# A change to a kernel

A Trainium2 kernel in raw Bass. Each change is traced through the code before it is run; then its result is given, and at the end why.

## The inputs

From the reference program:

~~~python
D_MODEL = 1024
BATCH = 1
SEQ = 512
DEPTH = 1
GRID_W = 64
CTX_LEN = 256
D_MIX = D_MODEL
RET_HEADS = 4
RET_WIDTH = D_MIX // 2
RET_DK = RET_WIDTH // RET_HEADS
RET_DV = RET_WIDTH // RET_HEADS
GLA_HEADS = 4
GLA_WIDTH = D_MIX - RET_WIDTH
GLA_DV = GLA_WIDTH // GLA_HEADS
GLA_DK = GLA_DV // 2
GLA_RANK = 16
GLA_GATE_NORM = 16.0
CHUNK = 64
ROPE_BASE = 10000.0
N_KEYS = 128
N_EXPERTS = N_KEYS * N_KEYS
PEER_HEADS = 8
PEER_TOPK = 16
PEER_DQ = 256
PEER_BLOCK = 128
N_MOD = 6
EPS = 1e-6
IN_SIZES = (RET_WIDTH, RET_WIDTH, RET_WIDTH, RET_WIDTH,
            GLA_HEADS * GLA_DK, GLA_HEADS * GLA_DK, GLA_WIDTH, GLA_WIDTH,
            GLA_RANK, GLA_RANK)
IN_COLS = sum(IN_SIZES)
F32 = jnp.float32
PLE_DIM = 256
D_MIX_2 = D_MODEL
CONV_WIDTH = D_MIX_2 // 2
CONV_HEADS = 8
POOL_WIDTH = D_MIX_2 - CONV_WIDTH
POOL_WINDOWS = (2, 4, 8, 16)
POOL_GROUP = POOL_WIDTH // len(POOL_WINDOWS)
IN_PROJ_WIDTH = 3 * CONV_WIDTH + POOL_WIDTH
CONV_K = 3
PEER_QDIM = 256
def setup_inputs(seed=0):
    out = dict(first_inputs(seed))
    for name, value in second_inputs(seed + 1).items():
        if name != "x":
            out[name + "_2"] = value
    return out
def setup_inputs(seed=0):
    import zlib
    import numpy as np
    out = dict(_drawn_inputs(seed))
    spreads = {}
    factors = {'norm1_w': 2.829,
     'gla_gk_bias_f': 3.721,
     'gla_gk_bias_b': 3.542,
     'g_ple_2': 7.811,
     'norm2_w': 2.708}
    for name, (base, spread) in spreads.items():
        noise = np.random.default_rng([zlib.crc32(name.encode()), seed]).standard_normal(out[name].shape)
        drawn = base * np.exp(spread * noise) if base else spread * noise
        out[name] = __import__('jax').numpy.asarray(drawn.astype(out[name].dtype))
    for name, factor in factors.items():
        out[name] = (out[name] * factor).astype(out[name].dtype)
    return out
~~~

## The kernel

This version passes the check below. Parts that the changes do not touch are left out, as marked.

~~~python
import numpy as np
from contextlib import ExitStack
import concourse.bass as bass
from concourse import mybir
P = 128
F32 = mybir.dt.float32
U32 = mybir.dt.uint32
ALU = mybir.AluOpType
ACT = mybir.ActivationFunctionType
AX_X = mybir.AxisListType.X
D = 1024
KT = D // P
L = 512
TT = L // P
# ... lines 15 to 25 left out
CW = 512
RING = 3
FWD, BWD = 0, 1
PH = 8
TOPK = 16
# ... lines 31 to 37 stand in the diff
TILE_ROWS = PH * TOPK
QUADS = P // 32
ALL_HEADS = 2 * N_HEADS
ALL_ROWS = 2 * N_ROWS
# ... lines 42 to 65 left out
    VEC_AT[_name] = sum(r for n, r in VEC[:len(VEC_AT)])
N_VEC = sum(r for _, r in VEC)
W_RQ, W_RK, W_RV, W_RG, W_GQK, W_GV, W_GG, W_LR = 0, 512, 1024, 1536, 2048, 2560, 3072, 3584
CHUNKS = [(("w_mod", 0), 0), (("w_mod", CW), 1), (("w_mod", CW * 2), 2), (("w_mod", CW * 3), 3), (("w_in", W_RK), 0),
# ... lines 70 to 76 stand in the diff
CHUNK_LAST_JOB.update({("w_mod", CW * i): ("mod", i) for i in range(4)})
SUMMED_CHUNKS = (6, 7, 8, 9, 4, 5, 10, 11)
SUM_AREA = (0, 1, 2, 3, 0, 1, 0, 1)
SUM_JOB = {6: ("modT", 6), 7: ("modT", 7), 8: ("modT", 8), 9: ("modT", 9),
           4: ("g1", 0), 5: ("g1", 1), 10: ("g2", 0), 11: ("g2", 1)}
def slot_of(i):
    return (4, 5, 6, 7, 0, 1)[i % 6] if i < OPENING else (i - OPENING + 2) % SLOTS
# ... lines 84 to 93 left out
def part_dot(n, part):
    return search_start(n) + (2 * part // 3 if n in TIGHT else part)
# ... lines 96 to 114 left out
def chunk_number(name, col=0):
    return [c for c, _ in CHUNKS].index((name, col))
def place_of(n):
    return CHUNKS[n][1]
def loads_of(n):
    return sum(place == place_of(n) for _, place in CHUNKS[:n + 1])
def chunk_before(n):
    return max((m for m in range(n) if place_of(m) == place_of(n)), default=None)
# ... lines 123 to 146 left out
        counts[g] = np.clip(t + w // 2, 0, L) - np.clip(t - w // 2, 0, L)
    return c, (1.0 / counts).astype(np.float32)
STATS = ([("n1", t) for t in range(TT)]
         + [("nf", 0), ("nf", 1), ("gm", 0), ("gm", 1), ("nf", 2), ("gm", 2), ("gf", 0), ("nf", 3), ("gm", 3)]
# ... lines 151 to 159 stand in the diff
        self.bank, self.before, self.turn, self.last_in = [], [], 0, {}
    def add(self, name, who, bank=None):
        if bank is None:
            bank, self.turn = self.turn, (self.turn + 1) % 8
        self.bank.append(bank)
        self.before.append(self.last_in.get(bank))
        self.last_in[bank] = len(self.names)
        self.names.append(name)
        self.who.append(who)
        self.total[who] += 1
        self.rank.append(self.total[who])
    def number(self, *name):
        return self.names.index(name)
    def upto(self, n):
        return {w: sum(x == w for x in self.who[:n]) for w in "AD"}
def plan_jobs():
    jobs = PsumJobs()
    def tile(name, t, banks=(None, None), engines="AD"):
        for half, (who, bank) in enumerate(zip(engines, banks)):
            jobs.add(("nt", name, t, half), who, bank)
# ... lines 180 to 242 left out
            jobs.add(("go", c, odd), "A")
    for t in range(TT):
        jobs.add(("gg", t), "A")
    for k in range(KT):
# ... lines 247 to 256 stand in the diff
        tile("gm", t, (6, 7))
    for j in range(4):
        jobs.add(("cc", j), "A", 4 + 2 * (j % 2))
        jobs.add(("cv", j), "D", 5 + 2 * (j % 2))
# ... lines 261 to 303 left out
def build(nc, a, consts, inv_counts, out):
    jobs = plan_jobs()
    with ExitStack() as ctx:
# ... lines 307 to 312 left out
        ring = sb("ring", [P, RING * KT * CW])
# ... lines 314 to 327 left out
        banks = ctx.enter_context(nc.psum_tensor("banks", [P, 8 * 512], F32))
        psum = [banks[:, 512 * i:512 * (i + 1)] for i in range(8)]
# ... lines 330 to 344 left out
        def chunk(n):
            place = place_of(n)
            if place < RING:
                return at(ring, place * KT * CW, KT, CW)
            return at(scr, (4096, 10240)[place - RING], KT, CW)
# ... lines 350 to 377 left out
        yT = hT
# ... lines 379 to 438 left out
        chunk_in = [sem(f"chunk_in{i}") for i in range(PLACES)]
# ... lines 440 to 472 left out
        def full(eng, *name):
            n = jobs.number(*name)
            eng.wait_ge(bank_ready, n + 1)
            return psum[jobs.bank[n]]
        def empty(eng, *name):
            n = jobs.number(*name)
            eng.wait_ge(emptied[jobs.who[n]], jobs.rank[n])
        def all_empty(eng, *last):
            for w, n in jobs.upto(jobs.number(*last) + 1).items():
                eng.wait_ge(emptied[w], n)
        def col_of(k):
            return (k % QUADS) * 4 + k // QUADS
        def chunk_read(eng, n):
            name, col = CHUNKS[n][0]
            if (name, col) in CHUNK_LAST_JOB:
                full(eng, *CHUNK_LAST_JOB[name, col])
            else:
                eng.wait_ge(mod_sum, SUMMED_CHUNKS.index(col // CW) + 1)
        def chunk_here(eng, n):
            eng.wait_ge(chunk_in[place_of(n)], 16 * loads_of(n))
            return chunk(n)
        program = ctx.enter_context(nc.Block())
        @program.sync
        def _(sp):
            wide = {"w_mod": a["w_mod"][0], "w_in": a["w_in"][0], "w_out": a["w_out"][0]}
            def load_chunk(name, c0):
# ... lines 499 to 501 left out
                sp.dma_start(chunk(n), wide[name].rearrange("(k p) n -> p k n", p=P)[:, :, c0:c0 + CW]
                             ).then_inc(chunk_in[place_of(n)], 16)
# ... lines 504 to 506 left out
            for c in range(4):
                load_chunk("w_mod", CW * c)
            load_chunk("w_in", W_RK)
# ... lines 510 to 512 left out
            load_chunk("w_mod", CW * 6)
            sp.dma_start(const[:, N_FIRST:], consts[:, N_FIRST:]).then_inc(const_in, 16)
            load_chunk("w_in", W_RQ)
            load_chunk("w_mod", CW * 7)
            load_chunk("w_in", W_RV)
            sp.dma_start(row_a[:, :], a["b_mod"][0, 2 * D:3 * D].partition_broadcast(P)).then_inc(row_a_in, 16)
            sp.wait_ge(gap_zeroed, 2)
            for d in (FWD, BWD):
                sp.dma_start(w_lr[:, :, 32 * d:32 * d + RANK],
                             a["w_in"][0].rearrange("(k p) n -> p k n", p=P)[:, :, W_LR + RANK * d:W_LR + RANK * (d + 1)]
# ... lines 523 to 528 left out
            for c in (8, 9, 4, 5, 10, 11):
                load_chunk("w_mod", CW * c)
            load_chunk("w_in", W_GQK)
            full(sp, "modT", 9)
            sp.dma_start(row_b[:, :], a["b_mod"][0, 5 * D:6 * D].partition_broadcast(P)).then_inc(row_b_in, 16)
            load_chunk("w_in", W_RG)
            load_chunk("w_in", W_GV)
            load_chunk("w_out", 0)
            load_chunk("w_in", W_GG)
            load_chunk("w_out", CW)
            w_q_rows = a["peer_w_q"][0].rearrange("(k p) n -> p k n", p=P)
            def load_block(i, w, part):
                sp.dma_start(block[i], w[:, :, part * CW:(part + 1) * CW]).then_inc(block_in[i], 16)
            full(sp, "go", TT - 1, 1)
            load_block(0, w_q_rows, 0)
            sp.dma_start(kT, a["peer_keys"]).then_inc(keys_in, 16)
            load_block(1, w_q_rows, 1)
# ... lines 546 to 552 stand in the diff
            w_q_2_rows = a["w_q_2"][0].rearrange("(k p) n -> p k n", p=P)
            CB, CC, CV, PU = range(4)
            for i, part in enumerate((CC, PU, CV)):
                sp.wait_ge(q_done, N_HEADS - PH + 2 * i + 2)
                load_block(i, w_in_2_rows, part)
# ... lines 558 to 599 left out
        def _(pool):
# ... lines 601 to 614 left out
                    nc.gpsimd.memset(u_pad[i][:, 0:PAD], 0.0).then_inc(pads_zeroed, 1)
            for i in range(ALL_ROWS):
                n, k, slot = i // TOPK, i % TOPK, slot_of(i)
                if k == 0:
# ... lines 619 to 626 stand in the diff
                                             ).then_inc(row_in[slot], 16)
                if i == N_ROWS - 120:
                    zero_pads()
        @program.tensor
        def _(pe):
            state_pe = {"job": 0}
            def opened(*name):
                n = jobs.number(*name)
                if jobs.before[n] is not None:
                    empty(pe, *jobs.names[jobs.before[n]])
                return psum[jobs.bank[n]]
            def begin(*name):
                n = state_pe["job"]
                assert jobs.names[n] == name, (jobs.names[n], name)
                state_pe["job"] += 1
                return opened(*name)
            def mm(o, lhsT, rhs, i, n):
                return nc.tensor.matmul(o, lhsT, rhs, start=(i == 0), stop=(i == n - 1))
            def use_chunk(name, c0):
                return chunk_here(pe, chunk_number(name, c0))
            def tile_rows(name, t):
                i = DIAGS.index((name, t))
                pe.wait_ge(t_diag, i + 1)
                for half in range(2):
                    o = begin("nt", name, t, half)
                    for k in range(4):
                        c0 = (4 * half + k) * P
                        last = mm(o[:, k * P:(k + 1) * P], X[:, t, c0:c0 + P], tile_diag[:, i % 3, :], 0, 1)
                    last.then_inc(bank_ready, 1)
            def to_rows(names, src, w, tiles):
                for name, t in zip(names, range(tiles)):
                    o = begin(*name)
                    for k in range(KT):
                        last = mm(o[:, :], src[:, k, t * P:(t + 1) * P], w[:, k, :], k, KT)
                    last.then_inc(bank_ready, 1)
            def to_cols(names, src, w, n, ready=None):
                for j, name in enumerate(names):
                    o = begin(*name)
                    for k in range(KT):
                        if ready is not None and j == 0:
                            empty(pe, *ready, k)
                        last = mm(o[:, 0:n], w[:, k, j * P:(j + 1) * P], src[:, k, :], k, KT)
                    last.then_inc(bank_ready, 1)
            pe.wait_ge(ident_in, 16)
            def modulation(c):
                w = use_chunk("w_mod", CW * c)
                o = begin("mod", c)
# ... lines 674 to 679 left out
            def modulation_cols(c):
                o = begin("modT", c)
                empty(pe, "mod", c)
                for j in range(4):
                    last = mm(o[:, 2 * j:2 * j + 2], mod_rows[:, c % 2, j * P:(j + 1) * P], e32[:, 0:2], 0, 1)
# ... lines 685 to 689 left out
            def summed_cols(c):
                o, w = begin("modT", c), summed_chunk(c)
                for j in range(4):
                    last = mm(o[:, j:j + 1], w[:, j * P:(j + 1) * P], tri(TRI_ONES)[:, 0:1], 0, 1)
                last.then_inc(bank_ready, 1)
            def gate_row(name, n, c):
                o = begin(name, n)
                mm(o[:, :], tri(TRI_ONES), summed_chunk(c), 0, 1).then_inc(bank_ready, 1)
            def turned(name, k, src, tiles):
                o = begin(*name)
# ... lines 700 to 742 left out
            for h in range(HEADS):
                for j in range(TT + TC):
                    o = begin("rs", h, j)
                    keys = rkT[:, h, j * P:(j + 1) * P] if j < TT else rkTc[:, h, (j - TT) * P:(j - TT + 1) * P]
                    mm(o[:, :], keys, rqT[:, h, :], 0, 1).then_inc(bank_ready, 1)
# ... lines 748 to 768 left out
            for t in range(TT + TC):
                o = begin("la", t)
                mm(o[:, :], lrT[:, t * P:(t + 1) * P], gk_up, 0, 1).then_inc(bank_ready, 1)
# ... lines 772 to 784 left out
            for p in range(PAIRS):
                for d in (FWD, BWD):
# ... lines 787 to 825 left out
                    for s in range(TT - 1):
                        o = begin("up", p, d, s)
                        c = s if d == FWD else TT - 1 - s
                        mm(o[:, 0:256], kdT[:, i, c, :], gv[:, c, p * 256:(p + 1) * 256], 0, 1).then_inc(bank_ready, 1)
# ... lines 830 to 873 left out
            def project(name, t, w, halves=(0, 1)):
                for n in halves:
                    o = begin(name, t, n)
                    for k in range(KT):
                        last = mm(o[:, :], yT[:, k, t * P:(t + 1) * P], w[n][:, k, :], k, KT)
                    last.then_inc(bank_ready, 1)
# ... lines 880 to 886 left out
            def scores_q(n):
# ... lines 888 to 898 left out
                for half in range(2):
                    c0 = (2 * (h % 2) + half) * P
                    for k in range(KT):
                        last = mm(q[:, half * P:(half + 1) * P], block[i][:, k, c0:c0 + P], hT[:, k, tokens], k, KT)
                last.then_inc(q_done, 1)
            def scores_s(n):
                h = n % PH
                s = psum[4 + n % 2][:, 2 * P:4 * P]
# ... lines 907 to 911 left out
                for half in range(2):
                    last = mm(s[:, half * P:(half + 1) * P], peer_qT[:, n % 2, half, :], kT[:, 2 * h + half, :], 0, 1)
# ... lines 914 to 918 left out
            def move_idx(n):
                pe.wait_ge(idx_expanded, n + 1)
                to_quads(psum[4 + n % 2][:, 0:TOPK], idx_x).then_inc(idx_moved, 1)
            def move_gate(n):
                pe.wait_ge(gate_expanded, n + 1)
                to_quads(psum[4 + n % 2][:, TOPK:2 * TOPK], gate_x).then_inc(gate_moved, 1)
            def add_pair(p):
# ... lines 926 to 929 left out
                for i in (2 * p, 2 * p + 1):
                    g = i % QUADS
                    pe.wait_ge(spread_set, i + 1)
                    for c in range(2):
                        last = nc.tensor.matmul(psum[2 + c][32 * g:32 * g + 32, :], spread[:, i % 8, :],
                                                rows[slot_of(i)][:, D + c * CW:D + (c + 1) * CW],
                                                start=(at_tile < 2), stop=(at_tile >= TILE_PAIRS - 2))
                    last.then_inc(summed, 1)
            def next_quads(it, g):
                if g == 0:
                    name, t = ("n1", 3) if it < TT else (("gf", 0) if it == TT else ("gf", 3))
# ... lines 941 to 955 left out
            def sums(first, last, beside):
# ... lines 957 to 960 left out
                for p in range(first, last):
# ... lines 962 to 974 left out
                    if p in move_at:
                        move_idx(move_at[p])
                        move_gate(move_at[p])
# ... lines 978 to 987 stand in the diff
                add_pair(2 * batch)
                add_pair(2 * batch + 1)
            def start_first():
                w = [use_chunk("w_out", CW * n) for n in range(2)]
# ... lines 992 to 1003 stand in the diff
                pe.wait_ge(idx_packed, 1)
                move_gate(0)
# ... lines 1006 to 1026 stand in the diff
                return last
            def early_cols(name, j, i, loads):
                pe.wait_ge(block_in[i], 16 * loads)
                o = begin(name, j)
# ... lines 1031 to 1038 left out
            def early_pool():
                pe.wait_ge(pool_w_in, 16)
                for g in range(4):
                    o = begin("py", g)
                    pe.wait_ge(pooled, g + 1)
                    mm(o[:, 0:EARLY], pool_w[:, g, :], mix[:, 4 + g, 0:EARLY], 0, 1).then_inc(bank_ready, 1)
            def rows_after(it, name, t):
                pe.wait_ge(xq_set, 3 * it + 3)
                tile_rows(name, t)
            def late_cols(name, i, loads):
                pe.wait_ge(block_in[i], 16 * loads)
                o = begin(name)
# ... lines 1051 to 1057 left out
            def late_gates():
                pe.wait_ge(block_in[2], 16 * 6)
                for n in range(2):
                    o = begin("cbL", n)
# ... lines 1062 to 1064 left out
            def late_pools():
                pe.wait_ge(late_pooled, 1)
                for n in range(2):
                    o = begin("pyL", n)
                    for g in (2 * n, 2 * n + 1):
                        last = mm(o[:, (g % 2) * LATE:(g % 2 + 1) * LATE], pool_w[:, g, :], yT[:, 4 + g, EARLY:L], 0, 1)
                    last.then_inc(bank_ready, 1)
            def project_2(t, n):
# ... lines 1073 to 1081 left out
                project("wo2", t, block, (n,))
# ... lines 1083 to 1085 left out
            def gate(t, n):
# ... lines 1087 to 1090 left out
                o = begin("gate", t, n)
                for k in range(KT):
                    last = mm(o[:, :], hT[:, k, t * P:(t + 1) * P], w_ple[:, k, n * CW:(n + 1) * CW], k, KT)
                last.then_inc(bank_ready, 1)
            def products(t):
# ... lines 1096 to 1099 left out
                for n in range(2):
                    o = begin("pp", t, n)
                    for k in range(2):
                        last = mm(o[:, :], pT[:, k, t * P:(t + 1) * P], w_proj[:, k, n * CW:(n + 1) * CW], k, 2)
                    last.then_inc(bank_ready, 1)
# ... lines 1105 to 1112 stand in the diff
                      257: next_project_2, 259: lambda: project_2(1, 1), 262: lambda: tile_rows("gm", 3),
                      264: first_late_cols, 266: lambda: late_cols("cvL", 2, 5), 269: lambda: late_cols("puL", 3, 4),
                      271: late_gates, 277: late_pools, 279: lambda: tile_rows("gf", 1),
                      282: lambda: project_2(2, 0), 285: lambda: project_2(2, 1), 288: lambda: project_2(3, 0),
                      291: lambda: project_2(3, 1), 295: lambda: tile_rows("gf", 2), 300: lambda: tile_rows("gf", 3),
                      395: lambda: rows_after(TT + 2, "gp", 0), 399: lambda: tile_rows("gp", 1),
# ... lines 1119 to 1127 stand in the diff
                beside[201 + 4 * j] = lambda j=j: early_cols("cv", j, 2, 2)
                beside[215 + 2 * j] = lambda j=j: early_cols("pu", j, 1, 2)
                beside[223 + 2 * j] = lambda j=j: early_cols("cb", j, 2, 3)
            sums(8, N_PAIRS, beside)
            tile_rows("gp", TT - 1)
# ... lines 1133 to 1136 left out
        def _(act):
# ... lines 1138 to 1154 left out
            def tile_root(name, t):
                act.wait_ge(t_mean, STATS.index((name, t)) + 1)
                nc.scalar.activation(tstat[:, 2, t:t + 1], tstat[:, 1, t:t + 1], ACT.Sqrt).then_inc(t_root, 1)
            def tile_out(name, t, gains, shifts):
                for half in range(2):
                    if jobs.who[jobs.number("nt", name, t, half)] == "A":
                        o = full(act, "nt", name, t, half)
                        for j in range(4):
                            k = 4 * half + j
                            ins = nc.scalar.activation(hT[:, k, t * P:(t + 1) * P], o[:, j * P:(j + 1) * P], ACT.Identity,
                                                       bias=shifts(k), scale=gains(k))
                        ins.then_inc(emptied["A"], 1)
            def added(name, t):
                empty(act, name, t, 1)
# ... lines 1169 to 1243 left out
            for part in (slice(0, TT), slice(TT, TT + TC)):
                nc.scalar.activation(la_tmp[:, part, :], la_tmp[:, part, :], ACT.Ln, bias=1.0).then_inc(la_ln, 1)
# ... lines 1246 to 1285 left out
            for k in range(0, KT, 2):
                copy_out(yT[:, k, :], "yT", k).then_inc(emptied["A"], 1)
            def softmax_exp(n):
                act.wait_ge(topped, n + 1)
                nc.scalar.activation(exp_s, top2, ACT.Exp, bias=neg_max, accum_out=exp_sum).then_inc(exp_done, 1)
            def q_out(n):
                act.wait_ge(q_done, n + 1)
                nc.scalar.activation(peer_qT[:, n % 2, :, :].rearrange("p a b -> p (a b)"), psum[4 + n % 2][:, 0:2 * P],
                                     ACT.Copy).then_inc(q_copied, 1)
            def s_out(n):
# ... lines 1296 to 1298 left out
                nc.scalar.activation(score[:, n % 2, :, :].rearrange("p a b -> p (a b)"), psum[4 + n % 2][:, 2 * P:4 * P],
                                     ACT.Copy).then_inc(s_copied, 1)
            def quads_out(it, g, bank):
# ... lines 1302 to 1304 left out
                nc.scalar.activation(xq[g], banks[:, CW * bank:CW * bank + D], ACT.Copy).then_inc(xq_set, 1)
# ... lines 1306 to 1324 left out
            def pairs(first, last, beside):
                query_at = {query_out_pair(n): n for n in range(4, ALL_HEADS)}
                score_at = {score_out_pair(n): n for n in range(3, ALL_HEADS)}
                exp_at = {exp_pair(n): n for n in range(3, ALL_HEADS)}
                for p in range(first, last):
                    it = (p + 2) // TILE_PAIRS
                    spread_pair(p)
                    if p == TILE_PAIRS * it - 2 and it < ALL_TILES:
                        quads_out(it, 0, 6)
                    if p == TILE_PAIRS * it - 1 and it < ALL_TILES:
                        quads_out(it, 1, 6)
                        quads_out(it, 2, 6)
                    if p % 2 == 1 and p + 1 < N_PAIRS:
                        gated_e32((p + 1) // 2)
                    if p in query_at:
                        q_out(query_at[p])
                    if p in exp_at:
                        softmax_exp(exp_at[p])
                    if p in score_at:
                        s_out(score_at[p])
                    if p in beside:
                        beside[p]()
            def start_first():
                added("wo", 0)
                tile_square("n1", 0)
                tile_root("n1", 0)
                tile_out("n1", 0, in_gain, in_shift)
                empty(act, "nt", "n1", 0, 0)
                empty(act, "nt", "n1", 0, 1)
                q_out(0)
                s_out(0)
                softmax_exp(0)
                quads_out(0, 0, 0)
                quads_out(0, 1, 2)
                quads_out(0, 2, 2)
                gated_e32(0)
# ... lines 1361 to 1372 stand in the diff
                act.wait_ge(*ready)
                for t in tiles:
                    tile_square(name, t)
                for t in tiles:
                    tile_root(name, t)
# ... lines 1378 to 1387 left out
            def pool_rows(g):
                copy_out(yT[:, 4 + g, 0:EARLY], "py", g, scale=col("pool_scale_2", g)).then_inc(emptied["A"], 1)
            in_gain, in_shift = (lambda k: gain[:, 2, k:k + 1]), (lambda k: mod[:, 3 * KT + k, 0:1])
            def square_of(name, t, *ready):
# ... lines 1392 to 1398 stand in the diff
                    square_of(name, t, ready[0], ready[1] + t)
            def roots(name, tiles):
                for t in tiles:
                    tile_root(name, t)
            def late_rows():
                for n in range(2):
                    o = full(act, "pyL", n)
                    for g in (2 * n, 2 * n + 1):
                        last = nc.scalar.activation(yT[:, 4 + g, EARLY:L], o[:, (g % 2) * LATE:(g % 2 + 1) * LATE], ACT.Copy,
# ... lines 1408 to 1421 left out
            def gated(t):
                added("pp", t)
                tile_square("fin", t)
                tile_root("fin", t)
            ffn_gain = lambda k: col("g_ffn_2", k)
            def gated_square(t):
                added("pp", t)
                tile_square("fin", t)
            beside = {133: lambda: two_squares("nf", (x_added, 2)), 135: lambda: roots("nf", (0, 1)),
                      139: lambda: two_squares("gm", (x_new, 1)), 141: lambda: roots("gm", (0, 1)),
                      145: lambda: tile_out("gm", 0, mix_gain, no_shift), 149: lambda: tile_out("gm", 1, mix_gain, no_shift),
                      193: lambda: square_of("nf", 2, x_added, 4), 194: lambda: tile_root("nf", 2),
                      195: lambda: square_of("gm", 2, x_new, 3), 196: lambda: tile_root("gm", 2),
                      198: lambda: tile_out("gm", 2, mix_gain, no_shift), 233: all_pool_rows,
                      238: lambda: opening_square("wo2", "gf", 0), 239: lambda: tile_root("gf", 0),
                      241: lambda: tile_out("gf", 0, ffn_gain, no_shift),
                      257: lambda: square_of("nf", 3, x_added, 5), 258: lambda: tile_root("nf", 3),
                      259: lambda: square_of("gm", 3, x_new, 4), 260: lambda: tile_root("gm", 3),
                      263: lambda: opening_square("wo2", "gf", 1), 264: lambda: tile_out("gm", 3, mix_gain, no_shift),
                      265: lambda: tile_root("gf", 1), 266: late_c, 271: late_u, 278: late_rows,
                      281: lambda: tile_out("gf", 1, ffn_gain, no_shift),
                      290: lambda: opening_square("wo2", "gf", 2), 292: lambda: tile_root("gf", 2),
                      296: lambda: opening_square("wo2", "gf", 3), 297: lambda: tile_out("gf", 2, ffn_gain, no_shift),
                      298: lambda: tile_root("gf", 3), 302: lambda: tile_out("gf", 3, ffn_gain, no_shift),
                      389: lambda: two_squares("gp", (x_added, TT + 2)), 391: lambda: roots("gp", (0, 1)),
                      395: lambda: tile_out("gp", 0, ple_gain, no_shift), 399: lambda: tile_out("gp", 1, ple_gain, no_shift),
                      441: lambda: gates(0), 454: lambda: gated_square(0), 456: lambda: tile_root("fin", 0),
                      451: lambda: square_of("gp", 2, x_added, TT + 4), 453: lambda: tile_root("gp", 2),
                      455: lambda: gates(1), 461: lambda: tile_out("gp", 2, ple_gain, no_shift),
# ... lines 1451 to 1459 stand in the diff
            start_first()
            pairs(8, N_PAIRS, beside)
            mid_squares("gp", (3,), (x_added, 1 + 2 * TT))
            tile_out("gp", 3, ple_gain, no_shift)
# ... lines 1464 to 1466 left out
        def _(dve):
# ... lines 1468 to 1478 left out
            def tile_mean(name, t):
                dve.wait_ge(t_sq, STATS.index((name, t)) + 1)
                V.tensor_scalar(tstat[:, 1, t:t + 1], tstat[:, 0, t:t + 1], 1.0 / D, EPS, ALU.mult, ALU.add).then_inc(t_mean, 1)
            def tile_rstd(name, t):
                s = STATS.index((name, t))
                dve.wait_ge(t_root, s + 1)
                V.reciprocal(tstat[:, 3, t:t + 1], tstat[:, 2, t:t + 1]).then_inc(t_rstd, 1)
                dve.wait_ge(t_rstd, s + 1)
                if (name, t) in DIAGS:
                    i = DIAGS.index((name, t))
                    if i >= 3:
                        full(dve, "nt", *DIAGS[i - 3], 1)
                    V.tensor_scalar(tile_diag[:, i % 3, :], ident, tstat[:, 3, t:t + 1], None, ALU.mult).then_inc(t_diag, 1)
            def tile_stats(name, t):
                tile_mean(name, t)
                tile_rstd(name, t)
            def tile_out(name, t, gains, shifts):
                o = full(dve, "nt", name, t, 1)
                for k in range(4):
                    dst, src = hT[:, 4 + k, t * P:(t + 1) * P], o[:, k * P:(k + 1) * P]
                    if shifts is None:
                        ins = V.tensor_scalar(dst, src, gains(4 + k), None, ALU.mult)
                    else:
                        ins = V.tensor_scalar(dst, src, gains(4 + k), shifts(4 + k), ALU.mult, ALU.add)
                ins.then_inc(emptied["D"], 1)
            def tile_final(name, t, weights, done):
                tile_rstd(name, t)
# ... lines 1506 to 1511 left out
                V.tensor_copy(mod_rows[:, c % 2, :], o[:, :]).then_inc(emptied["D"], 1)
# ... lines 1513 to 1602 left out
                V.tensor_tensor(r, o[:, :], r, ALU.add).then_inc(emptied["D"], 1)
# ... lines 1604 to 1618 left out
                    V.tensor_tensor(r_p[:, j, :], o[:, :], m, ALU.mult).then_inc(emptied["D"], 1)
# ... lines 1620 to 1647 left out
                V.tensor_scalar(la[:, t, :], o[:, :], 0.0, 1.0 / GATE_NORM, ALU.min, ALU.mult).then_inc(emptied["D"], 1)
# ... lines 1649 to 1659 left out
                V.tensor_copy(gv[:, t, :], o[:, :]).then_inc(emptied["D"], 1)
            head_roots(0)
            o = full(dve, "gvc", 1)
            V.tensor_copy(gvc[:, 1, :], o[:, :]).then_inc(emptied["D"], 1)
# ... lines 1664 to 1672 left out
                    V.tensor_copy(G, o[:, :]).then_inc(emptied["D"], 1)
# ... lines 1674 to 1688 left out
                    V.tensor_copy(state[64:128, i, c, :], o[64:128, DV:2 * DV]).then_inc(emptied["D"], 1)
# ... lines 1690 to 1717 left out
            for k in range(1, KT, 2):
                o = full(dve, "yT", k)
                V.tensor_copy(yT[:, k, :], o[:, :]).then_inc(emptied["D"], 1)
            empty(dve, "g1", 1)
            dve.wait_ge(gains_done, 3)
            def add_projection(layer, name, t, halves=(0, 1)):
                for n in halves:
                    o, x = full(dve, name, t, n), X[:, t, n * CW:(n + 1) * CW]
                    if layer == 0:
                        V.tensor_tensor(o[:, :], o[:, :], row_a[:, n * CW:(n + 1) * CW], ALU.mult).then_inc(wo_mul, 1)
                        dve.wait_ge(wo_mul, PROJECTED.index((t, n)) + 1)
                    V.tensor_tensor(x, o[:, :], x, ALU.add).then_inc(emptied["D"], 1)
            def route(n, part):
# ... lines 1731 to 1774 left out
                if part == 7:
# ... lines 1776 to 1782 left out
                if part == 8:
# ... lines 1784 to 1786 left out
                if part == 9:
# ... lines 1788 to 1792 left out
                if part == 10:
# ... lines 1794 to 1797 left out
                if part == 11:
# ... lines 1799 to 1804 left out
            def route_parts(n, first, last):
                for part in range(first, last):
                    route(n, part)
            def pack_idx(n):
# ... lines 1809 to 1811 left out
                V.tensor_copy(idx_v[:, n % IDX_HEADS, :], psum[4 + n % 2][:, 0:TOPK]).then_inc(idx_packed, 1)
            def pack_gate(n):
                dve.wait_ge(gate_moved, n + 1)
                V.tensor_copy(gate_v[:, n % IDX_HEADS, :], psum[4 + n % 2][:, TOPK:2 * TOPK]).then_inc(gate_packed, 1)
# ... lines 1816 to 1819 left out
            def dot(i):
                n, k, g, it = i // TOPK, i % TOPK, i % QUADS, i // TILE_ROWS
                if i % TILE_ROWS < QUADS:
                    if g < 3:
                        dve.wait_ge(xq_set, 3 * it + g + 1)
                    else:
                        dve.wait_ge(xq_last, it + 1)
                dve.wait_ge(row_in[slot_of(i)], 16 * slot_round(i))
                u = rows[slot_of(i)][:, 0:D]
                V.tensor_tensor_reduce(u, u, xq[g], 1.0, 0.0, ALU.mult, ALU.add, dots[:, n % 2, k:k + 1]).then_inc(dotted, 1)
            def dots_of(first, last, beside):
                part_at = {}
                for n in range(2, ALL_HEADS):
                    for part in range(ROUTE_PARTS):
                        part_at.setdefault(part_dot(n, part), []).append((n, part))
                pack_at = {pack_dot(n): n for n in range(2, ALL_HEADS)}
                for i in range(first, last):
                    dot(i)
                    if i % TILE_ROWS == 1 and i > TILE_ROWS:
                        add_output(i // TILE_ROWS - 1)
                    if i in beside:
                        beside[i]()
                    for n, part in part_at.get(i, ()):
                        route(n, part)
# ... lines 1844 to 1849 left out
                    V.tensor_tensor(peer_sum, peer_sum, row_b[:, :], ALU.mult).then_inc(sum_scaled, 1)
                    dve.wait_ge(sum_scaled, it + 1)
                V.tensor_tensor(X[:, t, :], peer_sum, X[:, t, :], ALU.add).then_inc(x_added, 1)
            def start_first():
# ... lines 1854 to 1872 stand in the diff
                for t in range(2):
                    tile_mean(name, t)
            def two_rstd(name):
                for t in range(2):
                    tile_rstd(name, t)
# ... lines 1878 to 1889 left out
                V.tensor_tensor(z[:, 1:1 + L - P], o[:, 0:L - P], c_gate[:, j % 2, :], ALU.mult).then_inc(emptied["D"], 1)
# ... lines 1891 to 1918 left out
            def gate_conv(j):
# ... lines 1920 to 1922 left out
                V.tensor_tensor(yT[:, j, 0:EARLY], o[:, 0:EARLY], mix[:, j, 0:EARLY], ALU.mult).then_inc(emptied["D"], 1)
# ... lines 1924 to 1935 left out
            def late_conv():
# ... lines 1937 to 1939 left out
                for j in range(4):
                    V.tensor_scalar(yT[:, j, EARLY:L], z_late[:, j, 0:LATE], col("conv_w_2", j), None, ALU.mult
                                    ).then_inc(conv_step, 1)
                for tap in (1, 2):
                    for j in range(4):
                        dve.wait_ge(conv_step, 12 + 4 * (tap - 1) + j + 1)
                        V.scalar_tensor_tensor(yT[:, j, EARLY:L], z_late[:, j, tap:tap + LATE], col("conv_w_2", 4 * tap + j),
                                               yT[:, j, EARLY:L], ALU.mult, ALU.add).then_inc(conv_step, 1)
            def late_gate():
                dve.wait_ge(conv_step, 24)
                for n in range(2):
                    o, y = full(dve, "cbL", n), yT[:, 2 * n:2 * n + 2, EARLY:L]
# ... lines 1952 to 1964 left out
            def late_pool():
                dve.wait_ge(late_step, 17)
                for g, w in enumerate(WINDOWS):
                    s0 = PAD - w // 2
                    V.tensor_tensor(yT[:, 4 + g, L - PAD:L], win_late[g][:, 0, s0 + P:s0 + LATE], inv_edge[:, 1, g, :],
                                    ALU.mult).then_inc(late_step, 1)
                    V.scalar_tensor_tensor(yT[:, 4 + g, EARLY:L - PAD], win_late[g][:, 0, s0:s0 + P], 1.0 / w,
                                           u_late[:, g, PAD:PAD + P], ALU.mult, ALU.subtract).then_inc(late_step, 1)
                dve.wait_ge(late_step, 25)
                V.tensor_tensor(yT[:, 4:8, L - PAD:L], yT[:, 4:8, L - PAD:L], u_late[:, :, PAD + P:PAD + LATE], ALU.subtract
                                ).then_inc(late_pooled, 1)
            ple_gain = lambda k: col("g_ple_2", k)
            def add_gated(t, n):
                empty(dve, "gate", t, n)
                o, x = full(dve, "pp", t, n), X[:, t, n * CW:(n + 1) * CW]
                V.tensor_tensor(o[:, :], o[:, :], ple_gate[:, t, n, :], ALU.mult).then_inc(ple_mul, 1)
                dve.wait_ge(ple_mul, 2 * t + n + 1)
                V.tensor_tensor(x, o[:, :], x, ALU.add).then_inc(emptied["D"], 1)
            def final(t):
                dve.wait_ge(row_b_in, 32)
                tile_final("fin", t, row_b[:, :], out_ready)
# ... lines 1986 to 1993 stand in the diff
                      388: lambda: tile_mean("nf", 2), 390: lambda: mid_final(2), 393: lambda: tile_mean("gm", 2),
                      395: lambda: tile_rstd("gm", 2), 398: lambda: tile_out("gm", 2, mix_gain, None),
                      463: lambda: two_gate_convs(0), 464: lambda: two_gate_convs(2),
                      473: lambda: second(0, 0), 477: lambda: second(0, 1), 479: lambda: tile_mean("gf", 0),
                      481: lambda: tile_rstd("gf", 0), 484: lambda: tile_out("gf", 0, ffn_gain, None),
                      516: lambda: tile_mean("nf", 3), 518: lambda: mid_final(3), 520: lambda: second(1, 0),
                      521: lambda: tile_mean("gm", 3), 523: lambda: tile_rstd("gm", 3), 524: lambda: second(1, 1),
                      527: lambda: tile_out("gm", 3, mix_gain, None), 529: lambda: tile_mean("gf", 1),
                      533: lambda: tile_rstd("gf", 1), 537: late_inputs, 547: late_conv, 548: late_gate, 549: late_windows,
                      551: late_pool, 570: lambda: second(2, 0), 576: lambda: second(2, 1), 582: lambda: second(3, 0),
                      583: lambda: tile_mean("gf", 2), 587: lambda: tile_rstd("gf", 2), 588: lambda: second(3, 1),
                      595: lambda: tile_mean("gf", 3), 599: lambda: tile_rstd("gf", 3),
                      781: lambda: two_means("gp"), 785: lambda: two_rstd("gp"),
                      797: lambda: tile_out("gp", 0, ple_gain, None), 805: lambda: tile_out("gp", 1, ple_gain, None),
                      903: lambda: add_gated(0, 0), 906: lambda: add_gated(0, 1),
                      911: lambda: tile_mean("fin", 0), 915: lambda: final(0),
                      905: lambda: tile_mean("gp", 2), 909: lambda: tile_rstd("gp", 2),
                      921: lambda: add_gated(1, 0), 923: lambda: add_gated(1, 1), 925: lambda: tile_out("gp", 2, ple_gain, None),
                      929: lambda: tile_mean("fin", 1), 933: lambda: final(1),
# ... lines 2013 to 2020 stand in the diff
            start_first()
            dots_of(8, ALL_ROWS, beside)
            add_output(ALL_TILES - 1)
            tile_stats("gp", 3)
            tile_out("gp", 3, ple_gain, None)
            for n in range(2):
                add_gated(3, n)
            tile_mean("fin", 3)
            final(3)
_INPUTS = ["x", "ctx", "w_mod", "b_mod", "w_in", "ret_decay_f", "ret_decay_b", "gla_gk_up_f", "gla_gk_bias_f",
           "gla_gk_up_b", "gla_gk_bias_b", "w_out", "peer_w_q", "norm_f_w", "w_in_2", "pool_w_2", "w_o_2", "w_q_2",
# ... lines 2032 to 2049 left out
~~~

## The check

Each version is built for the chip and then run in the instruction-level simulator with its race detector on. The run must end, and the outputs must be finite and agree with the reference within bounds. A version can fail by a data race, a semaphore race, a deadlock, NaN or inf, wrong values, a read of memory that it has not written, or a refusal by the build. The simulator fills memory that was never written with NaN and refuses most reads of bytes that still belong to an earlier tile. The race detector takes semaphore waits and drains, with what follows from them, as order. Queue order serves between TensorE's matmuls and transposes, except in the row-tile case below; on another engine it does not order a compute instruction's write after an earlier compute instruction's read, whatever the distance. It also counts as data races, when nothing orders them, two engines on one PSUM bank and 32-partition quadrant, reads included; two matmuls from different row tiles of one tiling mode into one bank and quadrant; and two Pool instructions in which different Q7 cores both read or both write the same 16 partitions, the cores being counted from each operand's start partition. A wait on an engine's compute instruction covers its earlier compute instructions. Most reads of SBUF or PSUM bytes last written under another tensor's name are refused, padding included.

## Change 1, to the kernel above

~~~diff
--- before.py
+++ after.py
@@ -31,7 +31,7 @@
 NKEYS = 128
 PQ = PH * 2 * P
 SLOTS = 8
-OPENING = 36
+OPENING = 66
 N_HEADS = TT * PH
 IDX_HEADS = 16
 N_ROWS = N_HEADS * TOPK
@@ -70,7 +70,7 @@
           (("w_mod", CW * 6), 4), (("w_in", W_RQ), 1), (("w_mod", CW * 7), 3), (("w_in", W_RV), 2), (("w_mod", CW * 8), 4),
           (("w_mod", CW * 9), 3), (("w_mod", CW * 4), 1), (("w_mod", CW * 5), 3), (("w_mod", CW * 10), 1),
           (("w_mod", CW * 11), 3), (("w_in", W_GQK), 0), (("w_in", W_RG), 2), (("w_in", W_GV), 1), (("w_out", 0), 0),
-          (("w_in", W_GG), 1), (("w_out", CW), 2)]
+          (("w_in", W_GG), 1), (("w_out", CW), 2), (("w_out", 0), 2)]
 PLACES = 5
 CHUNK_LAST_JOB = {("w_in", W_RK): ("rkc", 1), ("w_in", W_RV): ("rvc", TC - 1), ("w_in", W_RQ): ("rq", HEADS - 1),
                   ("w_in", W_GQK): ("gkc",), ("w_in", W_GV): ("gvc", TC - 1), ("w_in", W_RG): ("rg", 3)}
@@ -151,9 +151,8 @@
          + [("gf", t) for t in (1, 2, 3)]
          + [("gp", 0), ("gp", 1), ("gp", 2), ("fin", 0), ("fin", 1), ("fin", 2), ("gp", 3), ("fin", 3)])
 DIAGS = [s for s in STATS if s[0] not in ("nf", "fin")]
-PROJECTED = ((0, 0), (0, 1), (1, 0), (2, 0), (3, 0), (1, 1), (2, 1), (3, 1))
+PROJECTED = ((0, 0), (0, 1), (1, 1), (2, 1), (3, 1), (1, 0), (2, 0), (3, 0))
 ROUTE_PARTS = 12
-LAST_HALVES = ((2, 0, 7), (3, 0, 6), (1, 1, 7), (2, 1, 6), (3, 1, 7))
 class PsumJobs:
     def __init__(self):
         self.names, self.who, self.rank, self.total = [], [], [], {"A": 0, "D": 0}
@@ -247,10 +246,12 @@
         jobs.add(("yT", k), alternate(k))
     for n in range(2):
         jobs.add(("wo", 0, n), "D")
-    jobs.add(("wo", 1, 0), "D", 6)
+    jobs.add(("wo", 1, 1), "D", 6)
     tile("n1", 0, (0, 1))
-    for t, n, bank in LAST_HALVES:
-        jobs.add(("wo", t, n), "D", bank)
+    jobs.add(("wo", 2, 1), "D", 7)
+    jobs.add(("wo", 3, 1), "D", 6)
+    for t in (1, 2, 3):
+        jobs.add(("wo", t, 0), "D", 7 - t % 2)
     for t in (1, 2, 3):
         tile("n1", t, (6, 7), "AA")
     for t in range(TT - 1):
@@ -546,7 +547,11 @@
             load_block(2, w_q_rows, 2)
             full(sp, "yT", KT - 1)
             load_block(3, w_q_rows, 3)
-            all_empty(sp, "wo", TT - 1, 1)
+            full(sp, "wo", TT - 1, 1)
+            again = len(CHUNKS) - 1
+            sp.dma_start(chunk(again), wide["w_out"].rearrange("(k p) n -> p k n", p=P)[:, :, 0:CW]
+                         ).then_inc(chunk_in[place_of(again)], 16)
+            all_empty(sp, "wo", TT - 1, 0)
             sp.dma_start(row_a[:, :], a["norm_f_w"].partition_broadcast(P)).then_inc(row_a_in, 16)
             w_in_2_rows = a["w_in_2"][0].rearrange("(k p) n -> p k n", p=P)
             w_o_2_rows = a["w_o_2"][0].rearrange("(k p) n -> p k n", p=P)
@@ -619,8 +624,10 @@
                     pool.wait_ge(idx_packed, n + 1)
                 if previous(i) is not None:
                     pool.wait_ge(summed, previous(i) + 1)
+                elif slot < 2:
+                    full(pool, "wo", 0, 0)
                 elif slot < 4:
-                    full(pool, "wo", TT - 1, slot // 2)
+                    full(pool, "wo", TT - 1, 0)
                 table = a["peer_rows"] if i < N_ROWS else a["expert_rows_2"]
                 nc.gpsimd.indirect_dma_start(rows[slot], None, table,
                                              bass.IndirectOffsetOnAxis(idx_v[:, n % IDX_HEADS, col_of(k):col_of(k) + 1], 0)
@@ -978,10 +985,11 @@
                     add_pair(p)
                     if p in beside:
                         beside[p]()
-            def project_part(name, t, w, part):
-                o = begin(name, t, 1) if part == 0 else psum[jobs.bank[jobs.number(name, t, 1)]]
+            def project_part(t, part):
+                w = chunk_here(pe, len(CHUNKS) - 1)
+                o = begin("wo", t, 0) if part == 0 else psum[jobs.bank[jobs.number("wo", t, 0)]]
                 for k in range(KT // 2 * part, KT // 2 * (part + 1)):
-                    last = mm(o[:, :], yT[:, k, t * P:(t + 1) * P], w[1][:, k, :], k, KT)
+                    last = mm(o[:, :], yT[:, k, t * P:(t + 1) * P], w[:, k, :], k, KT)
                 if part == 1:
                     last.then_inc(bank_ready, 1)
             def add_batch(batch):
@@ -992,12 +1000,12 @@
                 empty(pe, "yT", KT - 2)
                 empty(pe, "yT", KT - 1)
                 project("wo", 0, w)
-                project("wo", 1, w, (0,))
+                project("wo", 1, w, (1,))
                 tile_rows("n1", 0)
                 all_empty(pe, "nt", "n1", 0, 1)
                 scores_q(0)
                 scores_s(0)
-                project("wo", 2, w, (0,))
+                project("wo", 2, w, (1,))
                 quad_rows(0, 0, 0)
                 move_idx(0)
                 quad_rows(0, 1, 2)
@@ -1006,21 +1014,18 @@
                 pe.wait_ge(xq_set, 2)
                 quad_rows(0, 2, 2)
                 quad_rows(0, 3, 0)
-                project("wo", 3, w, (0,))
                 scores_q(1)
                 scores_s(1)
                 add_batch(0)
+                project("wo", 3, w, (1,))
+                move_idx(1)
+                move_gate(1)
                 scores_q(2)
                 scores_s(2)
-                move_idx(1)
-                move_gate(1)
                 add_batch(1)
-                project_part("wo", 1, w, 0)
+                add_batch(2)
                 scores_q(3)
-                add_batch(2)
-                project_part("wo", 1, w, 1)
                 add_batch(3)
-                return w
             def mix_products(o, w, c0, tokens):
                 for k in range(KT):
                     last = mm(o, w[:, k, c0:c0 + P], hT[:, k, tokens], k, KT)
@@ -1105,8 +1110,8 @@
             def second_gate():
                 pe.wait_ge(xq_set, 3 * 2 * TT)
                 gate(1, 0)
-            w = start_first()
-            beside = {21: lambda: tile_rows("n1", 1), 25: lambda: tile_rows("n1", 2), 29: lambda: tile_rows("n1", 3),
+            start_first()
+            beside = {24: lambda: tile_rows("n1", 1), 28: lambda: tile_rows("n1", 2), 32: lambda: tile_rows("n1", 3),
                       145: lambda: rows_after(2, "gm", 0), 149: lambda: tile_rows("gm", 1), 197: lambda: rows_after(3, "gm", 2),
                       199: first_cols, 232: early_pool,
                       234: lambda: project_2(0, 0), 236: lambda: project_2(0, 1), 240: lambda: tile_rows("gf", 0),
@@ -1119,9 +1124,9 @@
                       439: lambda: gate(0, 0), 441: lambda: gate(0, 1), 450: lambda: products(0),
                       453: second_gate, 455: lambda: gate(1, 1), 457: lambda: products(1), 461: lambda: tile_rows("gp", 2),
                       465: lambda: gate(2, 0), 467: lambda: gate(2, 1), 469: lambda: products(2)}
-            for t in (2, 3):
-                beside[4 * t + 1] = lambda t=t: project_part("wo", t, w, 0)
-                beside[4 * t + 3] = lambda t=t: project_part("wo", t, w, 1)
+            for t in (1, 2, 3):
+                beside[7 + 4 * t] = lambda t=t: project_part(t, 0)
+                beside[9 + 4 * t] = lambda t=t: project_part(t, 1)
             for j in range(4):
                 if j > 0:
                     beside[199 + 4 * j] = lambda j=j: early_cols("cc", j, 0, 2)
@@ -1361,12 +1366,13 @@
                 q_out(1)
                 s_out(1)
                 pairs(0, 2, {})
+                softmax_exp(1)
                 q_out(2)
                 s_out(2)
-                softmax_exp(1)
-                pairs(2, 8, {})
+                pairs(2, 6, {})
                 q_out(3)
                 softmax_exp(2)
+                pairs(6, 8, {})
             no_shift = lambda k: 0.0
             mix_gain = lambda k: col("g_mix_2", k)
             def mid_squares(name, tiles, ready):
@@ -1392,7 +1398,10 @@
                 act.wait_ge(*ready)
                 tile_square(name, t)
             def opening_square(name, rows, t):
-                added(name, t)
+                if name == "wo":
+                    empty(act, name, t, 0)
+                else:
+                    added(name, t)
                 tile_square(rows, t)
             def two_squares(name, ready):
                 for t in range(2):
@@ -1451,9 +1460,9 @@
                       463: lambda: gated_square(1), 465: lambda: tile_root("fin", 1), 467: lambda: gates(2),
                       475: lambda: gated_square(2), 477: lambda: tile_root("fin", 2)}
             for t in (1, 2, 3):
-                beside[5 + 4 * t] = lambda t=t: opening_square("wo", "n1", t)
-                beside[7 + 4 * t] = lambda t=t: tile_root("n1", t)
-                beside[19 + 4 * t] = lambda t=t: tile_out("n1", t, in_gain, in_shift)
+                beside[11 + 4 * t] = lambda t=t: opening_square("wo", "n1", t)
+                beside[13 + 4 * t] = lambda t=t: tile_root("n1", t)
+                beside[22 + 4 * t] = lambda t=t: tile_out("n1", t, in_gain, in_shift)
             for j in range(4):
                 beside[201 + 4 * j] = lambda j=j: gate_cols(j)
                 beside[217 + 2 * j] = lambda j=j: pool_cols(j)
@@ -1854,19 +1863,19 @@
                 gains, shifts = (lambda k: gain[:, 2, k:k + 1]), (lambda k: mod[:, 3 * KT + k, 0:1])
                 add_projection(0, "wo", 0)
                 tile_stats("n1", 0)
-                add_projection(0, "wo", 1, (0,))
+                add_projection(0, "wo", 1, (1,))
                 tile_out("n1", 0, gains, shifts)
                 route_parts(0, 0, ROUTE_PARTS - 1)
                 pack_idx(0)
                 route_parts(0, ROUTE_PARTS - 1, ROUTE_PARTS)
-                add_projection(0, "wo", 2, (0,))
+                add_projection(0, "wo", 2, (1,))
                 pack_gate(0)
                 for i in range(4):
                     dot(i)
-                add_projection(0, "wo", 3, (0,))
-                for i in range(4):
-                    route_parts(1, 3 * i, 3 * i + 3)
-                    dot(4 + i)
+                route_parts(1, 0, ROUTE_PARTS)
+                add_projection(0, "wo", 3, (1,))
+                for i in range(4, 8):
+                    dot(i)
                 pack(1)
             mix_gain = lambda k: col("g_mix_2", k)
             def two_means(name):
@@ -1986,8 +1995,7 @@
             ffn_gain = lambda k: col("g_ffn_2", k)
             def second(t, n):
                 add_projection(1, "wo2", t, (n,))
-            beside = {13: lambda: add_projection(0, "wo", 1, (1,)), 24: lambda: add_projection(0, "wo", 2, (1,)),
-                      32: lambda: add_projection(0, "wo", 3, (1,)),
+            beside = {
                       269: lambda: two_means("nf"), 273: lambda: mid_final(0), 274: lambda: mid_final(1),
                       281: lambda: two_means("gm"), 285: lambda: two_rstd("gm"),
                       297: lambda: tile_out("gm", 0, mix_gain, None), 305: lambda: tile_out("gm", 1, mix_gain, None),
@@ -2013,8 +2021,9 @@
                       945: lambda: add_gated(2, 0), 947: lambda: add_gated(2, 1),
                       953: lambda: tile_mean("fin", 2), 957: lambda: final(2)}
             for t in (1, 2, 3):
-                beside[13 + 8 * t] = lambda t=t: tile_mean("n1", t)
-                beside[17 + 8 * t] = lambda t=t: tile_rstd("n1", t)
+                beside[21 + 8 * t] = lambda t=t: add_projection(0, "wo", t, (0,))
+                beside[25 + 8 * t] = lambda t=t: tile_mean("n1", t)
+                beside[28 + 8 * t] = lambda t=t: tile_rstd("n1", t)
             for j in range(4):
                 beside[407 + 8 * j] = lambda j=j: conv(j)
                 beside[437 + 4 * j] = lambda j=j: pool_window(j)
~~~

### Trace

1. Hunks in order.
- `OPENING` goes from 36 to 66: row slots stay on the six-way pattern longer.
- `CHUNKS` gains a second `("w_out", 0)` at place 2.
- `PROJECTED` is reordered and `LAST_HALVES` dropped.
- The `wo` jobs are reordered: (1,1) bank 6, (2,1) bank 7, (3,1) bank 6, then (1,0), (2,0), (3,0) in banks 6, 7, 6.
- SP reloads `w_out` columns 0:512 into place 2 and refills `row_a` later.
- Pool waits change for slots 0 to 3.
- PE: `project_part` uses the reloaded chunk, `start_first` is reordered, `beside` keys move.
- ACT: `softmax_exp(1)` and `(2)` move, `opening_square` waits on half 0, keys move.
- DVE: projections and `route_parts(1, ...)` are reordered, keys move.

2. Does the duplicate name confuse the lookup? `chunk_number` uses `.index`, so `("w_out", 0)` still gives the place 0 entry. `again = len(CHUNKS) - 1` gives place 2. The entries at place 2 are w_mod 2, `W_RV`, `W_RG`, `w_out` CW and the new one, so `loads_of` is 5 and the wait is 80. The fourth load still waits for 64. The fifth increment is issued only after `full(sp, "wo", TT - 1, 1)`, which follows PE's wait for 64, so no other increment can meet that wait. Closed.

3. Does the reload overwrite weights still in use? Place 2 held `w[1]`, read for (0,1), (1,1), (2,1) and (3,1). The job (3,1) is the last, and the DMA waits for its `bank_ready`. `project_part` waits for the full 80 before reading `w[:, k, :]`. The Trainium skill's DMA page takes the full increment as proof that the data has landed. Closed.

4. Do PE's begins match the job list? PE issues wo(0,0), (0,1), (1,1), the two n1 halves, (2,1), (3,1). Pairs 11/13, 15/17 and 19/21 then carry the parts of (1,0), (2,0) and (3,0), and pairs 24, 28 and 32 carry n1 1 to 3. That is exactly the list, so the assert in `begin` holds. `7 - t % 2` gives 6, 7, 6.

5. Bank reuse: (3,1) in bank 6 waits for DVE to empty (1,1). (1,0) waits for (3,1), (2,0) waits for (2,1) in bank 7, and (3,0) waits for (1,0), emptied at dot 29, while PE needs it at pair 19. n1 1 waits for (3,0), emptied at dot 45, while PE pair 24 already needs dot 49. Each wait is met earlier in the pipeline. Between parts 0 and 1 the accumulating pairs write banks 2 and 3, so the has_written bits of banks 6 and 7 stay untouched.

6. DVE ranks: it empties (0,0), (0,1), (1,1), the n1 0 second half, (2,1), (3,1), (1,0), (2,0), (3,0). This is job order, so `emptied["D"]` ranks are true. `PROJECTED` has the same order, so each `wo_mul` wait equals its own increment.

7. Is anything squared before X is complete? For t = 1 to 3 half 0 is now last, and `empty(act, name, t, 0)` waits for it. Tile 0 and `wo2` still end on half 1 and use `added`. Closed. `yT = hT` makes n1 output overwrite yT tokens of tile t. That output needs the statistics, which need both halves of wo t, so PE's reads are done first.

8. Slots. Rows 0 to 65 use 4,5,6,7,0,1 and row 66 takes slot 2. Row 4 takes slot 0 after `full(pool, "wo", 0, 0)`. Place 0's weights are now read only by (0,0), since later half-0 jobs use place 2. Rows 66 and 67 take slots 2 and 3 after `full(pool, "wo", TT - 1, 0)`, the last read of the reload. The old waits tied slots 0/1 to place 0 and 2/3 to place 2. Row 68 returns to slot 4, last used by row 60. The bodies of `previous` and `slot_round` are left out.

9. Can Pool at row 66 deadlock against PE? (3,0) ends at pair 21, whose rows are 42 and 43, all below 66. PE needs the reload, SP needs only (3,1), and (3,1) comes in `start_first`. No cycle.

10. Start order. DVE does dots 0 to 3, then all of route 1, then wo(3,1). ACT does pairs 0 and 1 from those dots, then `softmax_exp(1)`, which route 1 needs. PE has issued `scores_s(1)`, adds batch 0, projects (3,1), then `move_idx(1)` and `move_gate(1)` need route 1. `scores_q(2)` follows, and ACT's `q_out(2)` now stands after the exp, so there is no cycle of waits here. Dots 4 to 7 follow (3,1), so batch 1 has its inputs.

11. ACT `pairs(2, 6)` uses rows to 11, matching PE's batches 1 and 2 before `scores_q(3)`. Then `softmax_exp(2)` stands before pairs 6 and 7. Could `topped` for head 2 come too late? With six slots, dot 18 needs row 12 summed, so head 2's top part has to sit at dot 17 or earlier. Loop routing begins at dot 8 at the earliest, and one part per dot from there would put that part well inside the limit. `search_start` and the part bodies are left out; no printed line shows a cycle.

12. Later keys. t = 1: DVE dot 29 waits for PE pair 13 (dots to 27). ACT pair 15 (dots to 31) squares and DVE means at 33. ACT root at pair 17 needs dots to 35, and DVE reads it at 36. t = 3: dot 45 against pair 21 (43), mean 53−4 = 49 against pair 23 (47), rstd 52 against pair 25 (51). Margins are at least one dot, the same as `tile_root("nf", 3)` at 258 against `mid_final(3)` at 518. PE at 24, 28, 32 and ACT at 26, 30, 34 keep producer before consumer.

13. `row_a` refill: `all_empty(sp, "wo", TT - 1, 0)` covers all nine DVE emptyings up to the last multiply by `row_a`. DVE's dot 45 reads it before that count, so the overwrite is ordered.

14. Banks 4 and 5 in the new start: `move_idx(1)` waits for route 1's `idx_expanded`, hence follows `s_out(1)`. The waits in `scores_q` against `pack_gate(0)` and `pack(1)` are left out; the alternation of heads by `n % 2` is unchanged.

15. Weighing: the riskiest new access is the reload over place 2, closed by `full(sp, "wo", TT - 1, 1)` before it, the 80 count before its reads, and `full(pool, "wo", TT - 1, 0)` before slots 2 and 3. The remaining doubt is a scheduling cycle through the left-out positions of head 2 with only six slots. The printed lines point to a run that ends with correct values.

Verdict before the run: it passes the check (chance of passing: 77 in 100).

### Result

The version passed the check. It also gave the right result on a Trainium2 chip.

## Why change 1 passed

A near version deadlocked:

~~~text
DeadlockException: Deadlock detected!
simulate(): machine quiescent with 14 timeline(s) still parked — deadlock:
  Core 0: DVE waits for an instruction of its own.
  Core 0: DVE is stuck at I-21991 (EventSemaphore, just before kernel.py:1500): t_rstd (Sem141) is 2 and must be >= 4. DVE I-23430 (Reciprocal, kernel.py:1494) would add 1, but comes 1023 instructions after this wait, on the same engine; 19 more instructions would add to it.
  Core 0: ACT is stuck at I-13225 (Activation, kernel.py:1169): bank_ready 
~~~

From that version to this one:

~~~diff
--- before.py
+++ after.py
@@ -2024,5 +2024,5 @@
                 beside[21 + 8 * t] = lambda t=t: add_projection(0, "wo", t, (0,))
                 beside[25 + 8 * t] = lambda t=t: tile_mean("n1", t)
-                beside[29 + 8 * t] = lambda t=t: tile_rstd("n1", t)
+                beside[28 + 8 * t] = lambda t=t: tile_rstd("n1", t)
             for j in range(4):
                 beside[407 + 8 * j] = lambda j=j: conv(j)
~~~

The easiest place to break is the DVE `beside` dictionary, where one key holds one action. Its loop over t = 1, 2, 3 writes projections at 29, 37, 45, means at 33, 41, 49 and, through `beside[28 + 8 * t] = lambda t=t: tile_rstd("n1", t)`, reciprocals at 36, 44, 52. These nine keys are distinct, so `if i in beside` calls each action once.

With `29 + 8 * t` the reciprocals fall at 37, 45, 53. Trip t = 2 then replaces the t = 1 reciprocal at 37 with its projection, and trip t = 3 replaces the t = 2 reciprocal at 45. Only n1 0 and n1 3 are left to run. At dot 53 `V.reciprocal` raises `t_rstd` from 1 to 2, while `dve.wait_ge(t_rstd, s + 1)` has s = 3 and needs 4. The message gives exactly those values, and places the next increment behind the wait on the same engine. ACT's stop on `bank_ready` is likely `tile_out` for n1 1, because PE never gets that tile's diagonal.

The deciding rule comes from the code: a later assignment to a key discards the earlier one. Key 36 also leaves room for its producer, since ACT takes the root of n1 1 at pair 17, whose rows end at 35.

The trace in hindsight. The forecast was right. Step 12 came nearest to the deciding place: its 29, 33, 36 and 45, 49, 52 recount correctly, and each reciprocal has its root ready. It tested only producer against consumer. It left out t = 2 (37, 41, 44) and did not ask whether two actions share a key, so the risk that stopped the near version was not closed. Steps 8, 11 and 14 rested partly on left-out lines (`previous`, `slot_round`, `search_start`, the waits in `scores_q`). The pass settles step 11's doubt about a cycle at head 2 for this schedule, and the correct chip run agrees.

To carry over. When a change moves actions stored in a dictionary by computed keys, list every key of every trip and check that none repeats. Where one key holds one action, a repeated key silently drops an action, and a semaphore count that includes it is then never reached if the other increments that would add to it come after the wait, on the same engine.
